# A change to a kernel

A Trainium2 kernel in Tile for eight cores. Each change is traced through the code before it is run; then its result is given, and at the end why.

## The inputs

From the reference program:

~~~python
D_MODEL = 1024
BATCH = 1
SEQ = 256
DEPTH = 2
N_MIXERS = 2
A_HEADS = 8
A_HEAD_DIM = D_MODEL // A_HEADS
MOBA_BLOCK = 256
MOBA_TOPK = 3
MOBA_QCHUNK = 64
R_HEADS = 4
R_QK_DIM = D_MODEL // R_HEADS
R_V_DIM = 2 * D_MODEL // R_HEADS
R_CHUNK = 128
D_FF = 4 * D_MODEL
ROPE_THETA = 10000.0
EPS = 1e-6
NEG = -1e30
N_A = (DEPTH + 1) // 2
N_R = DEPTH // 2
kernel_name = "moba_retention_hybrid_trunk"
_drawn_inputs = setup_float32
def setup_float32(seed: int = 0) -> dict:
    key = jax.random.key(0)
    ks = jax.random.split(key, 12)
    f32 = jnp.float32
    D = D_MODEL
    return {
        "x": jax.random.normal(ks[0], (BATCH, SEQ, D), f32),
        "norm_mix_g": 1.0 + 0.05 * jax.random.normal(ks[1], (DEPTH, D), f32),
        "norm_mlp_g": 1.0 + 0.05 * jax.random.normal(ks[2], (DEPTH, D), f32),
        "a_w_qkv": jax.random.normal(ks[3], (N_A, D, 3 * D), f32) * D ** -0.5,
        "a_q_gain": 1.0 + 0.05 * jax.random.normal(ks[4], (N_A, A_HEAD_DIM), f32),
        "a_k_gain": 1.0 + 0.05 * jax.random.normal(ks[5], (N_A, A_HEAD_DIM), f32),
        "a_w_o": jax.random.normal(ks[6], (N_A, D, D), f32) * D ** -0.5,
        "r_w_in": jax.random.normal(ks[7], (N_R, D, 6 * D), f32) * D ** -0.5,
        "r_w_out": jax.random.normal(ks[8], (N_R, 2 * D, D), f32) * (2 * D) ** -0.5,
        "mlp_w1": jax.random.normal(ks[9], (DEPTH, D, D_FF), f32) * D ** -0.5,
        "mlp_w2": jax.random.normal(ks[10], (DEPTH, D_FF, D), f32) * D_FF ** -0.5,
    }
def setup_float32(seed=0):
    import zlib
    import numpy as np
    out = dict(_drawn_inputs(seed))
    spreads = {}
    factors = {'a_q_gain': 4.726, 'a_k_gain': 4.112}
    for name, (base, spread) in spreads.items():
        noise = np.random.default_rng([zlib.crc32(name.encode()), seed]).standard_normal(out[name].shape)
        drawn = base * np.exp(spread * noise) if base else spread * noise
        out[name] = __import__('jax').numpy.asarray(drawn.astype(out[name].dtype))
    for name, factor in factors.items():
        out[name] = (out[name] * factor).astype(out[name].dtype)
    return out
def setup_inputs():
    return {k: jnp.asarray(v).astype(jnp.bfloat16) for k, v in setup_float32(0).items()}
~~~

## The kernel

This version passes the check below.

~~~python
import numpy as np
import ml_dtypes
import concourse.bass as bass
from concourse.libnrt import PhysicalAddress
from concourse.replica_groups import get_dma_mask_from_physical, get_hbm_peer, logical_to_physical_core_id
from concourse import mybir
F32 = mybir.dt.float32
BF = mybir.dt.bfloat16
ALU = mybir.AluOpType
ACT = mybir.ActivationFunctionType
AX = mybir.AxisListType
P = 128
C8 = ("core_a", "core_b", "hbm")
EPS = 1e-6
THETA = 10000.0
def input_shard_spec():
    return {
        "norm_mlp_g": (None, C8),
        "a_w_o": (None, None, C8),
        "r_w_out": (None, C8, None),
        "mlp_w1": (None, None, C8),
        "mlp_w2": (None, C8, None),
    }
def _tables():
    pos = np.arange(256, dtype=np.float64)
    inv = THETA ** (-np.arange(64, dtype=np.float64) / 64)
    ang = (pos[:, None] * inv[None, :]).reshape(2, P, 64).transpose(1, 0, 2)
    rope_a = np.stack([np.cos(ang), np.sin(ang)], 2)
    inv = THETA ** (-np.arange(128, dtype=np.float64) / 128)
    ang = inv[:, None] * pos[None, :]
    rope_r = np.stack([np.cos(ang), np.sin(ang)], 1)
    s = np.arange(P)[:, None]
    t = np.arange(256)[None, :]
    dec = []
    for core in range(8):
        lg = np.log1p(-(2.0 ** (-5.0 - core // 2)))
        d = np.where(t >= s, np.exp(lg * np.maximum(t - s, 0)), 0.0) / 16.0
        dec.append(d)
    dec = np.concatenate(dec, 0)
    f = lambda a: np.ascontiguousarray(a, dtype=np.float32)
    return f(rope_a), f(rope_r), f(dec)
def kernel(tc, ins, outs):
    nc = tc.nc
    out = outs[0]
    V, S, G, T, SP = nc.vector, nc.scalar, nc.gpsimd, nc.tensor, nc.sync
    rope_a_np, rope_r_np, dec_np = _tables()
    d_rope_a = nc.inline_tensor(rope_a_np, name="rope_a")
    d_rope_r = nc.inline_tensor(rope_r_np, name="rope_r")
    d_dec = nc.inline_tensor(dec_np, name="decay")
    ET = mybir.EngineType
    TT = (0, 1)
    with (
        tc.sbuf_pool(name="sb", bufs=1) as sb,
        tc.psum_pool(name="ps", bufs=1) as ps,
        tc.manual_schedule(engines={ET.PE, ET.DVE, ET.Activation, ET.Pool, ET.SP}),
    ):
        def tile(shape, dt, name):
            return sb.tile(shape, dt, name=name)
        _n = [0]
        def psum(shape, dt=F32):
            _n[0] += 1
            return ps.tile(shape, dt, name=f"ps{_n[0]}", tag="b", bufs=7)
        xt = [tile([P, 1024], BF, f"xt{t}") for t in TT]
        gin = tile([8, P], BF, "gin")
        grow = tile([P, 256], BF, "grow")
        gow = tile([4, P], BF, "gow")
        wqkv = tile([P, 3, 8, P], BF, "wqkv")
        rope_a = [tile([P, 2, 64], F32, f"rope_a{t}") for t in TT]
        x0 = tile([P, 2, P], BF, "x0")
        wo = tile([P, 8, P], BF, "wo")
        w1 = [tile([P, 8, 512], BF, f"w1_{i}") for i in range(2)]
        w2 = [tile([P, 4, 1024], BF, f"w2_{i}") for i in range(2)]
        win = tile([P, 8, 768], BF, "win")
        wout = tile([P, 2, 1024], BF, "wout")
        rope_r = tile([P, 2, 256], F32, "rope_r")
        dec = tile([P, 256], F32, "dec")
        V.memset(grow[:], 0.0)
        load = SP.dma_start
        S.dma_start(out=xt[0][:], in_=ins["x"][0, 0:P, :])
        S.dma_start(out=gin[:], in_=ins["norm_mix_g"][0].rearrange("(k c) -> k c", c=P))
        S.dma_start(out=grow[0:1, P:256], in_=ins["a_k_gain"][0:1, :])
        S.preload_act_table_set("natural_log_exp_and_others")
        G.dma_start(out=rope_a[0][:], in_=d_rope_a[:, 0, :, :])
        G.dma_start(out=grow[0:1, 0:P], in_=ins["a_q_gain"][0:1, :])
        pid = SP.partition_id()
        ident_t = tile([P, P], BF, "ident")
        G.memset(ident_t[:], 0.0)
        G.affine_select(ident_t[:], ident_t[:], [[-1, P]], ALU.not_equal, 1.0, base=0, channel_multiplier=1)
        def load_w(j):
            load(
                out=wqkv[:, j],
                in_=ins["a_w_qkv"][0, :, bass.ds(pid * P + j * 1024, P)].rearrange("(k p) c -> p k c", p=P),
            )
        load_w(1)
        load_w(0)
        load(out=rope_a[1][:], in_=d_rope_a[:, 1, :, :])
        load(out=xt[1][:], in_=ins["x"][0, P : 2 * P, :])
        load_w(2)
        wz = tile([P, 512], BF, "wz")
        V.memset(wz[:], 0.0)
        pwarm = ps.tile([P, 512], F32, name="pwarm", tag="d", bufs=1)
        def warm(n, cols=512):
            for _ in range(n):
                T.matmul(pwarm[:, 0:cols], lhsT=wz[:, 0:P], rhs=wz[:, 0:cols], start=True, stop=True)
        mhalf1 = tile([P, 1], F32, "mhalf1")
        V.memset(mhalf1[:], -0.5)
        eps_c = tile([P, 1], F32, "eps_c")
        V.memset(eps_c[:], EPS)
        lnd_c = tile([P, 1], F32, "lnd_c")
        V.memset(lnd_c[:], float(-0.5 * np.log(128.0)))
        ones_c = tile([P, 1], BF, "ones_c")
        V.memset(ones_c[:], 1.0)
        one_r = tile([P, 2, P], BF, "one_r")
        V.memset(one_r[:, 0, :], 1.0)
        V.memset(one_r[:, 1, :], -1.0)
        V.memset(gow[:], 0.0)
        ones_b = tile([P, P], BF, "ones_b")
        G.memset(ones_b[:], 1.0)
        one8 = tile([P, 8], F32, "one8")
        V.memset(one8[:], 1.0)
        mask_t = tile([P, P], BF, "maskb")
        id32 = tile([P, P], F32, "id32")
        G.memset(mask_t[:], 0.0)
        G.affine_select(mask_t[:], mask_t[:], [[-1, P]], ALU.is_ge, -1e30, base=0, channel_multiplier=1)
        G.tensor_copy(id32[:], ident_t[:])
        ident, maskb = ident_t[:], mask_t[:]
        SYNC = mybir.DependencyInfo(mybir.DependencyClass.Sync, mybir.DependencyReason.DATA)
        def after(point, items):
            for dst, src in items:
                i = load(out=dst, in_=src)
                if point is not None:
                    tc.add_manual_dep(i.ins, point.ins.name, SYNC, reason="release")
        def chunks(dst, src, step):
            return [(dst[:, a : a + step], src[:, a : a + step]) for a in range(0, dst.shape[1], step)]
        L_w1 = [chunks(w1[i], ins["mlp_w1"][i].rearrange("(k p) f -> p k f", p=P), 1) for i in range(2)]
        def halves(dst, src):
            return [
                (dst[:, k, h * 512 : (h + 1) * 512], src[:, k, h * 512 : (h + 1) * 512])
                for k in range(dst.shape[1])
                for h in range(2)
            ]
        L_w2 = [halves(w2[i], ins["mlp_w2"][i].rearrange("(k p) f -> p k f", p=P)) for i in range(2)]
        wi = ins["r_w_in"][0]
        L_win = []
        mine_off = (pid % 2) * 1024 + (pid // 2) * 256
        for j, off in enumerate([mine_off, pid * 256 + 2048, pid * 256 + 4096]):
            L_win.append(
                [
                    (
                        win[:, k : k + 2, j * 256 : (j + 1) * 256],
                        wi[k * P : (k + 2) * P, bass.ds(off, 256)].rearrange("(k p) c -> p k c", p=P),
                    )
                    for k in (0, 2, 4, 6)
                ]
            )
        L_rope = [(rope_r[:], d_rope_r[:, :, :])]
        L_dec = [(dec[:], d_dec[bass.ds(pid * P, P), :])]
        L_wout = halves(wout, ins["r_w_out"][0].rearrange("(k p) f -> p k f", p=P))
        L_wo = chunks(wo, ins["a_w_o"][0].rearrange("(k p) c -> p k c", p=P), 4)
        L_gow = [
            (gow[0:2, :], ins["norm_mlp_g"][:, :]),
            (gow[2:3, :], ins["norm_mix_g"][1:2, bass.ds(pid * P, P)]),
            (x0[:], ins["x"][0, :, bass.ds(pid * P, P)].rearrange("(t p) c -> p t c", p=P)),
        ]
        after(None, L_gow + L_wo + L_w1[0][0:6])
        og = [tile([P, 2, 8, 64], BF, f"og{t}") for t in TT]
        xg = [[tile([P, 8, P] if i == 1 else [P, 2, 8, 64], BF, f"xg{i}{t}") for t in TT] for i in range(3)]
        U2 = [slice(0, 64), slice(64, 128)]
        rg = [[tile([P, 8, P], BF, f"rg{i}{t}") for t in TT] for i in range(3)]
        sg = [[tile([P, 8], F32, f"sg{i}{t}") for t in TT] for i in range(3)]
        yg = [tile([P, 8], F32, f"yg{t}") for t in TT]
        fg = [tile([P, 8, P], BF, "fg0")]
        rh = [tile([P, 8, 64], BF, f"rh{h}") for h in range(2)]
        fh = [tile([P, 8, 64], BF, f"fh{h}") for h in range(2)]
        xo = tile([P, 2, 64], F32, "xo")
        rg[2].pop()
        qk = [tile([P, 2, 2, P], BF, f"qk{t}") for t in TT]
        recv = og + sum(xg, []) + sum(rg, []) + sum(sg, []) + yg + fg[0:1] + rh + qk + fh + [xo]
        with tc.collective(
            replica_groups=[list(range(8))], shared_outs=[b[:] for b in recv], sems=len(recv) + 3 + 8
        ) as cc:
            sem = {id(b): cc.sems[i] for i, b in enumerate(recv)}
            def gather(dst, src):
                pat = "R p f -> S p R f" if len(dst.shape) == 3 else "R p f -> S p (R f)"
                n = cc.remote_dma_broadcast_einops(dst[:], src, remote_sem=sem[id(dst)], repeat=pat)
                cc.wait_inc(sem[id(dst)], n, acquire=[dst[:]])
            sem_u = {id(b): cc.sems[len(recv) + 3 + i] for i, b in enumerate(og + sum(xg, []))}
            def gather_u(dst, u, src):
                m = (sem if u == 0 else sem_u)[id(dst)]
                d = dst[:, u] if len(dst.shape) == 4 else dst[:, :, U2[u]]
                n = cc.remote_dma_broadcast_einops(d, src, remote_sem=m, repeat="R p f -> S p R f")
                cc.wait_inc(m, n, acquire=[d])
            def a2a(dst, src):
                n = cc.remote_dma_broadcast_einops(
                    dst[:], src, remote_sem=sem[id(dst)], rearrange="R p S f -> S p R f"
                )
                cc.wait_inc(sem[id(dst)], n, acquire=[dst[:]])
            def pair_exchange(t, src):
                m, done = sem[id(qk[t])], cc.sems[len(recv) + t]
                for arm in tc.SwitchCoreId([ET.Pool], n=128):
                    peer = get_hbm_peer(arm.pa)
                    dst = qk[t][:, arm.logical % 2]
                    cc.remote_dma_fused(
                        [
                            bass.RemoteDMATransfer(
                                dma_engine_mask=peer.peer_dma_mask,
                                src=src,
                                dsts=[
                                    bass.Dst(dst, rid=arm.pa.rid, pnc=arm.pa.pnc, write_sem=m.sem),
                                    bass.Dst(dst, rid=peer.peer_routing_id, pnc=peer.peer_pid, write_sem=m.sem),
                                ],
                            )
                        ],
                        local_sem=done,
                    )
                cc.wait_inc(m, 2 * 16, acquire=[qk[t][:]])
                cc.wait_inc(done, 16, acquire_for_writing=[src])
            def spread(src):
                m, done = sem[id(xo)], cc.sems[len(recv) + 2]
                for arm in tc.SwitchCoreId([ET.Pool], n=512):
                    rank = arm.logical % 8
                    chip = [
                        PhysicalAddress.from_phys(
                            logical_to_physical_core_id(arm.logical - rank + r, arm.node_id_4), node_id=arm.node_id_4
                        )
                        for r in range(8)
                    ]
                    masks = [[get_dma_mask_from_physical(a.phys, b.phys) for b in chip] for a in chip]
                    for c in range(2):
                        r = 2 * (rank % 4) + c
                        cc.remote_dma(
                            xo[:, rank // 4], src[:, 64 * c : 64 * c + 64], remote_sem=m,
                            pid=chip[r].pnc, routing_id=chip[r].rid, dma_engine_mask=masks[rank][r], local_sem=done,
                        )
                    sent = sum(bin(masks[rank][2 * (rank % 4) + c]).count("1") for c in range(2))
                    got = sum(bin(masks[o][rank]).count("1") for o in (rank // 2, 4 + rank // 2))
                    cc.wait_inc(m, got, acquire=[xo[:]])
                    cc.wait_inc(done, sent, acquire_for_writing=[src])
            gb = tile([P, 2, 2, P], F32, "gb")
            ctab = tile([P, 2, 2, P], F32, "ctab")
            stab = tile([P, 2, 2, P], F32, "stab")
            def gain_rows():
                pg = psum([P, 2, 2, P])
                g2 = grow[:].rearrange("p (j c) -> p j c", j=2)
                T.matmul(pg[:, :, 0, :], lhsT=one_r[:, 0, :], rhs=g2, start=True, stop=True)
                T.matmul(pg[:, :, 1, 0:64], lhsT=one_r[:, 1, :], rhs=g2[:, :, 64:128], start=True, stop=True)
                T.matmul(pg[:, :, 1, 64:128], lhsT=one_r[:, 0, :], rhs=g2[:, :, 0:64], start=True, stop=True)
                for j in (1, 0):
                    S.copy(gb[:, j], pg[:, j])
            def rope_table(E, t, j, v):
                tab = (ctab, stab)[v][:, j, t].rearrange("p (h c) -> p h c", h=2)
                E.tensor_tensor(
                    tab,
                    rope_a[t][:, v].unsqueeze(1).broadcast_to([P, 2, 64]),
                    gb[:, j, v].rearrange("p (h c) -> p h c", h=2),
                    ALU.mult,
                )
            g0T = tile([P, 8], F32, "g0T")
            hT = [tile([P, 8, P], BF, f"hT{t}") for t in TT]
            msx = [tile([P, 1], F32, f"msx{t}") for t in TT]
            rsx = [tile([P, 1], F32, f"rsx{t}") for t in TT]
            epx = [tile([P, 1], F32, f"epx{t}") for t in TT]
            def gain0():
                pg = psum([P, 8], BF)
                T.transpose(pg[:], gin[:], ident[0:8, 0:8])
                V.tensor_copy(g0T[:], pg[:])
            def xT_mm(t, nv):
                pa = psum([P, nv, P], BF)
                pb = psum([P, 8 - nv, P], BF)
                for k in range(8):
                    T.transpose(pa[:, k, :] if k < nv else pb[:, k - nv, :], xt[t][:, k * P : (k + 1) * P], ident)
                return pa, pb
            def xT_copy(t, nv, pa, pb):
                V.tensor_tensor(
                    hT[t][:, 0:nv, :], pa[:], g0T[:, 0:nv].unsqueeze(2).broadcast_to([P, nv, P]), ALU.mult
                )
                for k in range(nv, 8):
                    S.activation(hT[t][:, k, :], pb[:, k - nv, :], ACT.Copy, scale=g0T[:, k : k + 1])
            junk = [tile([P, 1024], BF, f"junk{t}") for t in TT]
            mhalf = tile([P, 2], F32, "mhalf")
            def xstat0():
                S.activation(junk[0][:], xt[0][:], ACT.Square, scale=1.0 / 32.0, accum_out=msx[0][:])
            def xstat1(h):
                c = slice(h * 512, (h + 1) * 512)
                if h == 0:
                    S.activation(
                        junk[1][:, c], xt[1][:, c], ACT.Square, scale=1.0 / 32.0, accum_out=mhalf[:, 0:1]
                    )
                else:
                    V.scalar_tensor_tensor(
                        junk[1][:, c], xt[1][:, c], 1.0 / 1024.0, xt[1][:, c], ALU.mult, ALU.mult,
                        accum_out=mhalf[:, 1:2],
                    )
            def xsum1():
                G.tensor_tensor(msx[1][:], mhalf[:, 0:1], mhalf[:, 1:2], ALU.add)
            def xeps(t):
                G.tensor_scalar(epx[t][:], msx[t][:], EPS, EPS, ALU.add, ALU.mult)
            def xrstd(t):
                if t == 1:
                    G.tensor_scalar(rsx[t][:], msx[t][:], EPS, None, ALU.add)
                    G.tensor_tensor(rsx[t][:], rsx[t][:], mhalf1[:], ALU.pow)
                    return
                S.activation(rsx[t][:], msx[t][:], ACT.Ln, bias=eps_c[:])
                S.activation(rsx[t][:], rsx[t][:], ACT.Exp, scale=-0.5)
            qT = [tile([P, P], BF, f"qT{t}") for t in TT]
            kT = [tile([P, P], BF, f"kT{t}") for t in TT]
            vv = [tile([P, P], BF, f"vv{t}") for t in TT]
            def qkv_mm(t, j):
                u = psum([P, P])
                for k in range(8):
                    T.matmul(u[:], lhsT=hT[t][:, k, :], rhs=wqkv[:, j, k], start=k == 0, stop=k == 7)
                return u
            def sumsq(u, t, j):
                nm = f"{t}{j}"
                ms = tile([P, 1], F32, "msq" + nm)
                jk = tile([P, P], BF, "jkq" + nm)
                S.activation(jk[:], u[:], ACT.Square, scale=P ** -0.5, accum_out=ms[:])
                return ms
            def fac_ln(ms, t):
                S.activation(ms[:], ms[:], ACT.Ln, bias=epx[t][:])
            def fac_exp(ms, t, j):
                f = tile([P, 1], F32, f"fqk{t}{j}")
                S.activation(f[:], ms[:], ACT.Exp, scale=-0.5, bias=lnd_c[:] if j == 0 else 0.0)
                return f
            ra = [[tile([P, P], F32, f"ra{t}{j}") for j in range(2)] for t in TT]
            rb = [[tile([P, P], F32, f"rb{t}{j}") for j in range(2)] for t in TT]
            rr = [[tile([P, P], BF, f"rr{t}{j}") for j in range(2)] for t in TT]
            def rope_mul(u, t, j, part):
                a, b, M = ra[t][j], rb[t][j], ALU.mult
                if part == 0:
                    V.tensor_tensor(a[:], u[:], ctab[:, j, t], M)
                else:
                    V.tensor_tensor(b[:, 0:64], u[:, 64:128], stab[:, j, t, 0:64], M)
                    V.tensor_tensor(b[:, 64:128], u[:, 0:64], stab[:, j, t, 64:128], M)
            def rope_add(t, j):
                dst = rr[t][0] if j == 0 else ra[t][1]
                V.tensor_tensor(dst[:], ra[t][j][:], rb[t][j][:], ALU.add)
            def rope(u, t, j):
                rope_mul(u, t, j, 0)
                rope_mul(u, t, j, 1)
                rope_add(t, j)
            def k_scale(t, f):
                S.activation(rr[t][1][:], ra[t][1][:], ACT.Copy, scale=f[:])
            def to_T(src):
                pt = psum([P, P], BF)
                T.transpose(pt[:], src[:], ident)
                return pt
            def v_scale(t, u):
                S.activation(vv[t][:], u[:], ACT.Copy, scale=rsx[t][:])
            def scores(t):
                n = (t + 1) * P
                pS = psum([P, n])
                for s in range(t + 1):
                    T.matmul(pS[:, s * P : (s + 1) * P], lhsT=qT[t][:], rhs=kT[s][:], start=True, stop=s < t)
                T.matmul(pS[:, t * P : n], lhsT=ident, rhs=maskb, start=False, stop=True)
                return pS
            def row_max(t, pS, fq):
                nm = tile([P, 1], F32, f"nm{t}")
                V.reduce_max(nm[:], pS[:], axis=AX.X, negate=True)
                V.tensor_tensor(nm[:], nm[:], fq[:], ALU.mult)
                return nm
            def exps(t, pS, nm, fq):
                pr = tile([P, (t + 1) * P], BF, f"pr{t}")
                sm = tile([P, 1], F32, f"sm{t}")
                S.activation(pr[:], pS[:], ACT.Exp, bias=nm[:], scale=fq[:], accum_out=sm[:])
                return pr, sm
            def norm_p(t, pr, sm):
                V.reciprocal(sm[:], sm[:])
                V.tensor_scalar(pr[:], pr[:], sm[:], None, ALU.mult)
            def probs_T(t, pr):
                pt = psum([P, t + 1, P], BF)
                for s in range(t + 1):
                    T.transpose(pt[:, s, :], pr[:, s * P : (s + 1) * P], ident)
                return pt
            def probs_copy(t, pt):
                pT = tile([P, t + 1, P], BF, f"pT{t}")
                V.tensor_copy(pT[:], pt[:])
                return pT
            def attn_out(t, pT):
                po = [psum([P, 64]) for _ in U2]
                for u, c in enumerate(U2):
                    for s in range(t + 1):
                        T.matmul(po[u][:], lhsT=vv[s][:], rhs=pT[:, s, c], start=s == 0, stop=s == t)
                for u in range(2):
                    ob = tile([P, 64], BF, f"ob{t}{u}")
                    i = V.tensor_copy(ob[:], po[u][:])
                    gather_u(og[t], u, ob[:])
                return i
            gT = tile([P, 4], F32, "gT")
            xres = [[tile([P, P], F32, f"xr{i}{t}") for t in TT] for i in range(4)]
            xgo = [[tile([P, P], F32, f"xgo{i}{t}") for t in TT] for i in range(3)]
            def gcol(i):
                j = (0, 2, 1)[i]
                return gT[:, j : j + 1]
            def residual_mm():
                pg = psum([P, 4], BF)
                T.transpose(pg[:], gow[:], ident[0:4, 0:4])
                S.copy(gT[:], pg[:])
                px = psum([P, 2, P], BF)
                for t in TT:
                    T.transpose(px[:, t, :], x0[:, t, :], ident)
                return px
            def residual_copy(t, px):
                S.copy(xres[0][t][:], px[:, t, :])
            def residual_gain(t, px):
                if t == 0:
                    S.activation(xgo[0][0][:], px[:, 0, :], ACT.Copy, scale=gcol(0))
                else:
                    G.tensor_scalar(xgo[0][t][:], xres[0][t][:], gcol(0), None, ALU.mult)
            rs1 = [tile([P, 1], F32, f"rs1{t}") for t in TT]
            epy = [tile([P, 1], F32, f"epy{t}") for t in TT]
            rs2 = [[tile([P, 1], F32, f"rq{i}{t}") for t in TT] for i in range(3)]
            ss_ = {}
            def advance_send(i, t, u, pacc):
                xs = tile([P, 64], BF, f"xs{i}{t}{u}")
                p = V.scalar_tensor_tensor(xs[:], pacc, gcol(i), xgo[i][t][:, U2[u]], ALU.mult, ALU.add)
                gather_u(xg[i][t], u, xs[:])
                return p
            def advance(i, t, pacc, between=None, defer=False, sent=False):
                p = None
                for u in range(2):
                    if not sent:
                        p = advance_send(i, t, u, pacc[u])
                if between:
                    between()
                def rest():
                    for u, c in enumerate(U2):
                        V.tensor_tensor(xres[i + 1][t][:, c], pacc[u], xres[i][t][:, c], ALU.add)
                    sq = tile([P, P], BF, f"sq{i}{t}")
                    S.activation(sq[:], xres[i + 1][t][:], ACT.Square, scale=1.0 / 32.0)
                    ss_[i, t] = sq
                if defer:
                    return p, rest
                rest()
                return p
            def send_stat(i, t):
                pss = psum([P, 1])
                T.matmul(pss[:], lhsT=ss_[i, t][:], rhs=ones_c[:], start=True, stop=True)
                ss = tile([P, 1], F32, f"ss{i}{t}")
                p = V.tensor_copy(ss[:], pss[:])
                gather(sg[i][t], ss[:])
                if i < 2:
                    V.tensor_scalar(xgo[i + 1][t][:], xres[i + 1][t][:], gcol(i + 1), None, ALU.mult)
                return p
            def stat(i, t):
                jk = tile([P, 8], F32, f"jst{i}{t}")
                ms = tile([P, 1], F32, f"mst{i}{t}")
                V.scalar_tensor_tensor(jk[:], sg[i][t][:], EPS / 8.0, one8[:], ALU.add, ALU.mult, accum_out=ms[:])
                V.reciprocal(rs2[i][t][:], ms[:])
                if i == 1:
                    V.tensor_scalar(rs1[t][:], ms[:], 4.0, None, ALU.mult)
                    G.tensor_tensor(rs1[t][:], rs1[t][:], mhalf1[:], ALU.pow)
                    V.tensor_scalar(epy[t][:], ms[:], EPS, None, ALU.mult)
            def wo_u(t, u):
                pa = psum([P, 64])
                for h in range(8):
                    T.matmul(pa[:], lhsT=wo[:, h, :], rhs=og[t][:, u, h, :], start=h == 0, stop=h == 7)
                return pa[:]
            def wo_mm(t):
                return [wo_u(t, u) for u in range(2)]
            def partial_mm(i, t, wk, lhs, scale, between=None, at=4, dve=(1, 3)):
                nk = len(lhs)
                pb = tile([P, 8, P], BF, f"pb{i}{t}")
                py = [psum([P, 2, P]) for _ in range(4)]
                for k0 in range(0, nk, 2):
                    for n in range(4):
                        if between and 2 * k0 + n == at:
                            between()
                        for k in range(k0, min(k0 + 2, nk)):
                            T.matmul(
                                py[n][:], lhsT=lhs[k], rhs=wk[:, k, n * 256 : (n + 1) * 256],
                                start=k == 0, stop=k == nk - 1,
                            )
                for n in range(4):
                    dst = pb[:, n * 2 : (n + 1) * 2, :]
                    if n not in dve:
                        S.activation(dst, py[n][:], ACT.Copy, scale=scale)
                    elif isinstance(scale, float):
                        p = V.tensor_copy(dst, py[n][:])
                    else:
                        p = V.tensor_scalar(dst, py[n][:], scale, None, ALU.mult)
                a2a(rg[i][t], pb[:])
                return p
            def partial_halves(wk, lhs, scale):
                py = [[psum([P, 4, 64]) for _ in range(2)] for _ in range(2)]
                for k0 in (0, 2):
                    for h in range(2):
                        for g in range(2):
                            for k in (k0, k0 + 1):
                                w = wk[:, k, 512 * h : 512 * h + 512].rearrange("p (s c) -> p s c", s=8)
                                T.matmul(
                                    py[h][g][:], lhsT=lhs[k],
                                    rhs=w[:, 4 * g : 4 * g + 4, :],
                                    start=k == 0, stop=k == 3,
                                )
                for h in range(2):
                    pb = tile([P, 8, 64], BF, f"pbh{h}")
                    S.activation(pb[:, 0:4, :], py[h][0][:], ACT.Copy, scale=scale)
                    p = V.tensor_scalar(pb[:, 4:8, :], py[h][1][:], scale, None, ALU.mult)
                    a2a(rh[h], pb[:])
                return p
            def reduce_T(i, t):
                pr_ = [psum([P, 64]) for _ in U2]
                order = (0, 1, 4, 5, 6, 7, 2, 3)
                for u, c in enumerate(U2):
                    for r in order:
                        w = dF[t][:, r // 2, c] if i == 1 else ident[:, c]
                        T.matmul(pr_[u][:], lhsT=rg[i][t][:, r, :], rhs=w, start=r == 0, stop=r == 3)
                return [a[:] for a in pr_]
            def up_mm(l, i, t, h, between=None):
                pu = psum([P, 2, P])
                for m in range(2):
                    if m == 1 and between:
                        between()
                    c = (2 * h + m) * P
                    for u, cu in enumerate(U2):
                        for k in range(8):
                            T.matmul(
                                pu[:, m, cu], lhsT=w1[l][:, k, c : c + P], rhs=xg[i][t][:, u, k, :],
                                start=k == 0, stop=k == 7,
                            )
                return pu
            def mlp_up_u(l, i, t, between=None, mid=None):
                pu = [psum([P, 2, P]) for _ in range(2)]
                for u, cu in enumerate(U2):
                    if u == 1 and between:
                        between()
                    for m in range(4):
                        if u == 0 and m == 2 and mid:
                            mid()
                        for k in range(8):
                            T.matmul(
                                pu[m // 2][:, m % 2, cu], lhsT=w1[l][:, k, m * P : (m + 1) * P],
                                rhs=xg[i][t][:, u, k, :], start=k == 0, stop=k == 7,
                            )
                return up_act(l, t, 0, pu[0]) + up_act(l, t, 1, pu[1])
            def up_act(l, t, h, pu):
                r = tile([P, 2, P], BF, f"r{l}{t}{h}")
                a = tile([P, 2, P], BF, f"a{l}{t}{h}")
                S.activation(r[:], pu[:], ACT.Relu)
                V.tensor_tensor(a[:], r[:], r[:], ALU.mult)
                return [a[:, 0, :], a[:, 1, :]]
            def mlp_up_h(l, i, t, h, between=None):
                return up_act(l, t, h, up_mm(l, i, t, h, between))
            def mlp_up(l, i, t):
                return mlp_up_h(l, i, t, 0) + mlp_up_h(l, i, t, 1)
            vr = [tile([P, 256], BF, f"vr{t}") for t in TT]
            def ret_mine(t, between=None, before_rope=None, mid_rope=None):
                tok = slice(t * P, (t + 1) * P)
                A = tile([P, 2, P], F32, f"rrA{t}")
                B = tile([P, 2, P], F32, f"rrB{t}")
                mk = tile([P, 2, P], BF, f"mk{t}")
                pq = [psum([P, P]) for _ in range(2)]
                cos, sin = rope_r[:, 0, tok], rope_r[:, 1, tok]
                for h in range(2):
                    if h == 1 and between:
                        between()
                    for u, cu in enumerate(U2):
                        for k in range(8):
                            T.matmul(
                                pq[h][:, cu], lhsT=win[:, k, h * P : (h + 1) * P], rhs=xg[1][t][:, k, cu],
                                start=k == 0, stop=k == 7,
                            )
                    if h == 0 and before_rope:
                        before_rope()
                    V.tensor_tensor(A[:, h, :], pq[h][:], cos, ALU.mult)
                    if h == 0:
                        V.tensor_tensor(B[:, 1, :], pq[0][:], sin, ALU.mult)
                        if mid_rope:
                            mid_rope()
                    else:
                        V.scalar_tensor_tensor(B[:, 0, :], pq[1][:], -1.0, sin, ALU.mult, ALU.mult)
                V.tensor_tensor(mk[:], A[:], B[:], ALU.add)
                pair_exchange(t, mk[:])
            def ret_v(t, between=None, at=4):
                pv = psum([P, 256])
                for k in range(8):
                    if k == at and between:
                        between()
                    T.matmul(pv[:], lhsT=xg[1][t][:, k, :], rhs=win[:, k, 256:512], start=k == 0, stop=k == 7)
                S.copy(vr[t][:], pv[:])
            RS = [tile([P, P], F32, f"RS{t}") for t in TT]
            dF = [tile([P, 4, P], BF, f"dF{t}") for t in TT]
            def ret_rs(t):
                dg = tile([P, P], BF, f"dg{t}")
                S.activation(dg[:], ident, ACT.Copy, scale=rs1[t][:])
                return dg
            def ret_rs_bc(t, dg):
                pr_ = psum([P, P])
                T.matmul(pr_[:], lhsT=ones_b[:], rhs=dg[:], start=True, stop=True)
                S.copy(RS[t][:], pr_[:])
            def ret_g_mm(t):
                pg = psum([P, 2, P])
                for m in range(2):
                    for k in range(8):
                        T.matmul(
                            pg[:, m, :], lhsT=win[:, k, 512 + m * P : 512 + (m + 1) * P], rhs=xg[1][t][:, k, :],
                            start=k == 0, stop=k == 7,
                        )
                return pg
            def ret_tanh(t, pg):
                th = tile([P, 2, P], F32, f"th{t}")
                gs = tile([P, 2, P], F32, f"gs{t}")
                V.tensor_tensor(gs[:], pg[:], RS[t][:].unsqueeze(1).broadcast_to([P, 2, P]), ALU.mult)
                S.activation(th[:], gs[:], ACT.Tanh)
                return gs, th
            def ret_silu(t, gs, th):
                V.scalar_tensor_tensor(gs[:], th[:], 1.0, gs[:], ALU.add, ALU.mult)
                return gs
            PTs = {}
            def ret_S(t):
                for s in range(t + 1):
                    pS = psum([P, P])
                    for h in range(2):
                        T.matmul(pS[:], lhsT=qk[s][:, 1, h, :], rhs=qk[t][:, 0, h, :], start=h == 0, stop=h == 1)
                    b = tile([P, P], BF, f"PT{t}{s}")
                    d = dec[:, (t - s) * P : (t - s + 1) * P]
                    V.scalar_tensor_tensor(b[:], pS[:], rs2[1][s][:], d, ALU.mult, ALU.mult)
                    PTs[t, s] = b
            def ret_Y(t):
                py = psum([P, 2, P])
                for e in range(2):
                    for s in range(t + 1):
                        T.matmul(
                            py[:, e, :], lhsT=vr[s][:, e * P : (e + 1) * P], rhs=PTs[t, s][:],
                            start=s == 0, stop=s == t,
                        )
                return py
            def ret_ysq(t, py):
                sq = tile([P, 2, P], BF, f"ysq{t}")
                return sq, S.activation(sq[:], py[:], ACT.Square, scale=512 ** -0.5)
            def ret_ystat(t, sq):
                ss = tile([P, 1], F32, f"yss{t}")
                pss = psum([P, 1])
                for e in range(2):
                    T.matmul(pss[:], lhsT=sq[:, e, :], rhs=ones_c[:], start=e == 0, stop=e == 1)
                V.tensor_copy(ss[:], pss[:])
                gather(yg[t], ss[:])
            def ret_z(t, py, gs):
                z = tile([P, 2, P], BF, f"z{t}")
                V.tensor_tensor(z[:], py[:], gs[:], ALU.mult)
                return [z[:, 0, :], z[:, 1, :]]
            def ret_F(t):
                ms = tile([P, 4], F32, f"msy{t}")
                F_ = tile([P, 4], F32, f"F{t}")
                y2 = yg[t][:].rearrange("p (h c) -> p h c", c=2)
                V.scalar_tensor_tensor(ms[:], y2[:, :, 0], epy[t][:], y2[:, :, 1], ALU.add, ALU.add)
                G.tensor_tensor(F_[:], ms[:], mhalf1[:].broadcast_to([P, 4]), ALU.pow)
                return F_
            def ret_dF(t, F_):
                for h in range(4):
                    if h < 2:
                        S.activation(dF[t][:, h, :], ident, ACT.Copy, scale=F_[:, h : h + 1])
                    else:
                        V.tensor_scalar(dF[t][:, h, :], ident, F_[:, h : h + 1], None, ALU.mult)
            xtok = [tile([P, P], F32, f"xtok{t}") for t in TT]
            def final_prep(t):
                px = psum([P, P])
                T.transpose(px[:], xres[3][t][:], id32[:])
                S.copy(xtok[t][:], px[:])
            def final(t):
                pr_ = psum([P, P])
                for r in range(8):
                    T.matmul(pr_[:], lhsT=ident, rhs=rg[2][t][:, r, :], start=r == 0, stop=r == 7)
                fb = tile([P, P], BF, f"fb{t}")
                V.tensor_tensor(fb[:], pr_[:], xtok[t][:], ALU.add)
                gather(fg[t], fb[:])
            def final_half(h):
                pr_ = psum([P, 64])
                for r in range(8):
                    T.matmul(pr_[:], lhsT=ident, rhs=rh[h][:, r, :], start=r == 0, stop=r == 7)
                fb = tile([P, 64], BF, f"fbh{h}")
                V.tensor_tensor(fb[:], pr_[:], xo[:, h, :], ALU.add)
                gather(fh[h], fb[:])
            def store(t, point):
                i = SP.dma_start(
                    out=out[0, t * P : (t + 1) * P, :].rearrange("p (r f) -> p r f", r=8), in_=fg[t][:]
                )
                if point is not None:
                    tc.add_manual_dep(i.ins, point.ins.name, SYNC, reason="release")
            def store_half(h):
                SP.dma_start(
                    out=out[0, P : 2 * P, 512 * h : 512 * h + 512].rearrange("p (r f) -> p r f", r=8), in_=fh[h][:]
                )
            warm(5)
            gain0()
            xstat0()
            xT_copy(0, 6, *xT_mm(0, 6))
            xeps(0)
            gain_rows()
            rope_table(G, 0, 1, 0)
            rope_table(V, 0, 1, 1)
            rope_table(G, 0, 0, 0)
            rope_table(G, 0, 0, 1)
            warm(1)
            k0 = qkv_mm(0, 1)
            ms = sumsq(k0, 0, 1)
            rope(k0, 0, 1)
            fac_ln(ms, 0)
            f = fac_exp(ms, 0, 1)
            xrstd(0)
            k_scale(0, f)
            for j in (1, 0):
                for v in range(2):
                    rope_table(G, 1, j, v)
            warm(2)
            q0 = qkv_mm(0, 0)
            rope(q0, 0, 0)
            ms = sumsq(q0, 0, 0)
            px1 = xT_mm(1, 7)
            ktp = to_T(rr[0][1])
            S.copy(kT[0][:], ktp[:])
            fac_ln(ms, 0)
            qtp = to_T(rr[0][0])
            S.copy(qT[0][:], qtp[:])
            fq0 = fac_exp(ms, 0, 0)
            xT_copy(1, 7, *px1)
            xstat1(0)
            warm(1)
            pS0 = scores(0)
            nm0 = row_max(0, pS0, fq0)
            k1 = qkv_mm(1, 1)
            xstat1(1)
            p0 = exps(0, pS0, nm0, fq0)
            v0 = qkv_mm(0, 2)
            ms1 = sumsq(k1, 1, 1)
            xsum1()
            xeps(1)
            v_scale(0, v0)
            q1 = qkv_mm(1, 0)
            norm_p(0, *p0)
            mq1 = sumsq(q1, 1, 0)
            fac_ln(ms1, 1)
            f = fac_exp(ms1, 1, 1)
            rope_mul(k1, 1, 1, 0)
            rope_mul(k1, 1, 1, 1)
            pt0 = probs_T(0, p0[0])
            pT0 = probs_copy(0, pt0)
            v1 = qkv_mm(1, 2)
            rope_add(1, 1)
            k_scale(1, f)
            rope_mul(q1, 1, 0, 0)
            after(attn_out(0, pT0), L_w1[0][6:8] + L_w2[0][0:1])
            rope_mul(q1, 1, 0, 1)
            rope_add(1, 0)
            xrstd(1)
            px = residual_mm()
            residual_gain(0, px)
            warm(2)
            ktp = to_T(rr[1][1])
            S.copy(kT[1][:], ktp[:])
            warm(1)
            qtp = to_T(rr[1][0])
            S.copy(qT[1][:], qtp[:])
            fac_ln(mq1, 1)
            fq1 = fac_exp(mq1, 1, 0)
            residual_copy(0, px)
            residual_copy(1, px)
            pa = [wo_u(0, 0)]
            pS1 = scores(1)
            pa.append(wo_u(0, 1))
            after(advance_send(0, 0, 0, pa[0]), L_w2[0][1:3])
            nm1 = row_max(1, pS1, fq1)
            after(advance_send(0, 0, 1, pa[1]), L_w2[0][3:6])
            residual_gain(1, px)
            v_scale(1, v1)
            p1 = exps(1, pS1, nm1, fq1)
            S.preload_act_table_set("exp_and_others")
            advance(0, 0, pa, lambda: norm_p(1, *p1), sent=True)
            warm(4)
            pT1 = []
            def probs1():
                pT1.append(probs_copy(1, probs_T(1, p1[0])))
            def attn1():
                after(attn_out(1, pT1[0]), L_w2[0][6:8] + L_win[0][0:2])
            a0 = mlp_up_u(0, 0, 0, attn1, probs1)
            send_stat(0, 0)
            def wo1():
                after(advance(0, 1, wo_mm(1)), L_win[0][2:4] + L_win[2][0:1])
                stat(0, 0)
            p = partial_mm(0, 0, w2[0], a0, rs2[0][0][:], wo1, 1)
            send_stat(0, 1)
            after(p, L_rope + L_win[2][1:4])
            a1 = mlp_up_u(0, 0, 1)
            after(advance(1, 0, reduce_T(0, 0)), L_win[1])
            stat(0, 1)
            after(
                partial_mm(
                    0, 1, w2[0], a1, rs2[0][1][:], lambda: after(send_stat(1, 0), L_dec)
                ),
                [],
            )
            stat(1, 0)
            ret_mine(0)
            dg = ret_rs(0)
            g0 = ret_g_mm(0)
            ret_rs_bc(0, dg)
            g0 = ret_tanh(0, g0)
            after(advance(1, 1, reduce_T(0, 1)), L_wout + L_w1[1][0:3])
            gs0 = ret_silu(0, *g0)
            ret_v(0, lambda: ret_S(0), 6)
            send_stat(1, 1)
            sq0, i = ret_ysq(0, ret_Y(0))
            after(i, L_w1[1][3:7])
            z0 = ret_z(0, ret_Y(0), gs0)
            fb_ = []
            ret_mine(1, None, lambda: (ret_ystat(0, sq0), stat(1, 1)), lambda: fb_.append(ret_F(0)))
            dg = ret_rs(1)
            after(partial_mm(1, 0, wout, z0, 1.0, dve=(1,)), L_w1[1][7:8] + L_w2[1][0:4])
            ret_dF(0, fb_[0])
            g1 = ret_g_mm(1)
            ret_rs_bc(1, dg)
            g1 = ret_tanh(1, g1)
            ret_v(1, lambda: ret_S(1), 3)
            gs1 = ret_silu(1, *g1)
            p, rest = advance(2, 0, reduce_T(1, 0), defer=True)
            after(p, L_w2[1][4:5])
            z1 = ret_z(1, ret_Y(1), gs1)
            sq1, i = ret_ysq(1, ret_Y(1))
            after(i, L_w2[1][5:8])
            warm(1)
            rest()
            partial_mm(1, 1, wout, z1, 1.0, lambda: ret_ystat(1, sq1), 1)
            F1 = ret_F(1)
            i = mlp_up_h(1, 2, 0, 0)
            pu = up_mm(1, 2, 0, 1, lambda: send_stat(2, 0))
            ret_dF(1, F1)
            i = i + up_act(1, 0, 1, pu)
            stat(2, 0)
            partial_mm(2, 0, w2[1], i, rs2[2][0][:], lambda: advance(2, 1, reduce_T(1, 1)), 0)
            final_prep(0)
            final_prep(1)
            send_stat(2, 1)
            i = mlp_up(1, 2, 1)
            spread(xtok[1][:])
            stat(2, 1)
            p = partial_halves(w2[1], i, rs2[2][1][:])
            final(0)
            store(0, p)
            final_half(0)
            final_half(1)
            for h in range(2):
                store_half(h)
~~~

## The check

Each version is built for the chip and then run in the instruction-level simulator with its race detector on. The run must end, and the outputs must be finite and agree with the reference within bounds. A version can fail by a data race, a semaphore race, a deadlock, NaN or inf, wrong values, a read of memory that it has not written, or a refusal by the build. The simulator fills memory that was never written with NaN and refuses most reads of bytes that still belong to an earlier tile. Tile gives a tile its slot at its first write; tiles of one tag take their slots in the order in which the code first writes them, while other ready work may be reordered; a deadlock over slots is found when the kernel is built. The race detector takes semaphore waits and drains, with what follows from them, as order. Queue order serves between TensorE's matmuls and transposes, except in the row-tile case below; on another engine it does not order a compute instruction's write after an earlier compute instruction's read, whatever the distance. It also counts as data races, when nothing orders them, two engines on one PSUM bank and 32-partition quadrant, reads included; two matmuls from different row tiles of one tiling mode into one bank and quadrant; and two Pool instructions in which different Q7 cores both read or both write the same 16 partitions, the cores being counted from each operand's start partition. A wait on an engine's compute instruction covers its earlier compute instructions. Most reads of SBUF or PSUM bytes last written under another tensor's name are refused, padding included.

## Change 1, to the kernel above

~~~diff
--- before.py
+++ after.py
@@ -29,24 +29,17 @@
     inv = THETA ** (-np.arange(128, dtype=np.float64) / 128)
     ang = inv[:, None] * pos[None, :]
     rope_r = np.stack([np.cos(ang), np.sin(ang)], 1)
-    s = np.arange(P)[:, None]
-    t = np.arange(256)[None, :]
-    dec = []
-    for core in range(8):
-        lg = np.log1p(-(2.0 ** (-5.0 - core // 2)))
-        d = np.where(t >= s, np.exp(lg * np.maximum(t - s, 0)), 0.0) / 16.0
-        dec.append(d)
-    dec = np.concatenate(dec, 0)
+    lg = np.repeat(np.log1p(-(2.0 ** (-5.0 - np.arange(8) // 2))), P)[:, None]
     f = lambda a: np.ascontiguousarray(a, dtype=np.float32)
-    return f(rope_a), f(rope_r), f(dec)
+    return f(rope_a), f(rope_r), f(lg)
 def kernel(tc, ins, outs):
     nc = tc.nc
     out = outs[0]
     V, S, G, T, SP = nc.vector, nc.scalar, nc.gpsimd, nc.tensor, nc.sync
-    rope_a_np, rope_r_np, dec_np = _tables()
+    rope_a_np, rope_r_np, lg_np = _tables()
     d_rope_a = nc.inline_tensor(rope_a_np, name="rope_a")
     d_rope_r = nc.inline_tensor(rope_r_np, name="rope_r")
-    d_dec = nc.inline_tensor(dec_np, name="decay")
+    d_lg = nc.inline_tensor(lg_np, name="log_decay")
     ET = mybir.EngineType
     TT = (0, 1)
     with (
@@ -74,6 +67,8 @@
         wout = tile([P, 2, 1024], BF, "wout")
         rope_r = tile([P, 2, 256], F32, "rope_r")
         dec = tile([P, 256], F32, "dec")
+        age = tile([P, 256], F32, "age")
+        lg = tile([P, 1], F32, "lg")
         V.memset(grow[:], 0.0)
         load = SP.dma_start
         S.dma_start(out=xt[0][:], in_=ins["x"][0, 0:P, :])
@@ -108,6 +103,8 @@
         V.memset(eps_c[:], EPS)
         lnd_c = tile([P, 1], F32, "lnd_c")
         V.memset(lnd_c[:], float(-0.5 * np.log(128.0)))
+        ln16_c = tile([P, 1], F32, "ln16_c")
+        V.memset(ln16_c[:], float(-np.log(16.0)))
         ones_c = tile([P, 1], BF, "ones_c")
         V.memset(ones_c[:], 1.0)
         one_r = tile([P, 2, P], BF, "one_r")
@@ -154,11 +151,11 @@
                 ]
             )
         L_rope = [(rope_r[:], d_rope_r[:, :, :])]
-        L_dec = [(dec[:], d_dec[bass.ds(pid * P, P), :])]
         L_wout = halves(wout, ins["r_w_out"][0].rearrange("(k p) f -> p k f", p=P))
         L_wo = chunks(wo, ins["a_w_o"][0].rearrange("(k p) c -> p k c", p=P), 4)
         L_gow = [
             (gow[0:2, :], ins["norm_mlp_g"][:, :]),
+            (lg[:], d_lg[bass.ds(pid * P, P), :]),
             (gow[2:3, :], ins["norm_mix_g"][1:2, bass.ds(pid * P, P)]),
             (x0[:], ins["x"][0, :, bass.ds(pid * P, P)].rearrange("(t p) c -> p t c", p=P)),
         ]
@@ -544,6 +541,11 @@
                 return up_act(l, t, h, up_mm(l, i, t, h, between))
             def mlp_up(l, i, t):
                 return mlp_up_h(l, i, t, 0) + mlp_up_h(l, i, t, 1)
+            def ages():
+                G.iota(age[:], [[1, 256]], base=0, channel_multiplier=-1, allow_small_or_imprecise_dtypes=True)
+                G.affine_select(age[:], age[:], [[1, 256]], ALU.is_ge, 1e6, base=0, channel_multiplier=-1)
+            def decay():
+                S.activation(dec[:], age[:], ACT.Exp, scale=lg[:], bias=ln16_c[:])
             vr = [tile([P, 256], BF, f"vr{t}") for t in TT]
             def ret_mine(t, between=None, before_rope=None, mid_rope=None):
                 tok = slice(t * P, (t + 1) * P)
@@ -589,15 +591,23 @@
                 pr_ = psum([P, P])
                 T.matmul(pr_[:], lhsT=ones_b[:], rhs=dg[:], start=True, stop=True)
                 S.copy(RS[t][:], pr_[:])
-            def ret_g_mm(t):
+            def ret_g_mm(t, between=None, at=12):
                 pg = psum([P, 2, P])
                 for m in range(2):
                     for k in range(8):
+                        if between and 8 * m + k == at:
+                            between()
                         T.matmul(
                             pg[:, m, :], lhsT=win[:, k, 512 + m * P : 512 + (m + 1) * P], rhs=xg[1][t][:, k, :],
                             start=k == 0, stop=k == 7,
                         )
                 return pg
+            def ret_g_part(t, pg, m):
+                for k in range(8):
+                    T.matmul(
+                        pg[:, m, :], lhsT=win[:, k, 512 + m * P : 512 + (m + 1) * P], rhs=xg[1][t][:, k, :],
+                        start=k == 0, stop=k == 7,
+                    )
             def ret_tanh(t, pg):
                 th = tile([P, 2, P], F32, f"th{t}")
                 gs = tile([P, 2, P], F32, f"gs{t}")
@@ -703,6 +713,7 @@
             for j in (1, 0):
                 for v in range(2):
                     rope_table(G, 1, j, v)
+            ages()
             warm(2)
             q0 = qkv_mm(0, 0)
             rope(q0, 0, 0)
@@ -776,47 +787,51 @@
             a0 = mlp_up_u(0, 0, 0, attn1, probs1)
             send_stat(0, 0)
             def wo1():
-                after(advance(0, 1, wo_mm(1)), L_win[0][2:4] + L_win[2][0:1])
+                after(advance(0, 1, wo_mm(1)), L_win[0][2:4] + L_win[1][0:1])
                 stat(0, 0)
             p = partial_mm(0, 0, w2[0], a0, rs2[0][0][:], wo1, 1)
             send_stat(0, 1)
-            after(p, L_rope + L_win[2][1:4])
+            after(p, L_rope + L_win[1][1:4])
+            decay()
             a1 = mlp_up_u(0, 0, 1)
-            after(advance(1, 0, reduce_T(0, 0)), L_win[1])
+            after(advance(1, 0, reduce_T(0, 0)), L_win[2])
             stat(0, 1)
             after(
-                partial_mm(
-                    0, 1, w2[0], a1, rs2[0][1][:], lambda: after(send_stat(1, 0), L_dec)
-                ),
-                [],
+                partial_mm(0, 1, w2[0], a1, rs2[0][1][:], lambda: send_stat(1, 0)),
+                L_wout[0:2],
             )
             stat(1, 0)
             ret_mine(0)
             dg = ret_rs(0)
-            g0 = ret_g_mm(0)
+            ret_v(0)
             ret_rs_bc(0, dg)
+            p, rest = advance(1, 1, reduce_T(0, 1), defer=True)
+            after(p, L_wout[2:4] + L_w1[1][0:3])
+            g0 = ret_g_mm(0, lambda: ret_S(0), 11)
+            rest()
             g0 = ret_tanh(0, g0)
-            after(advance(1, 1, reduce_T(0, 1)), L_wout + L_w1[1][0:3])
+            py0 = ret_Y(0)
+            sq0, i = ret_ysq(0, py0)
+            after(i, L_w1[1][3:8])
             gs0 = ret_silu(0, *g0)
-            ret_v(0, lambda: ret_S(0), 6)
-            send_stat(1, 1)
-            sq0, i = ret_ysq(0, ret_Y(0))
-            after(i, L_w1[1][3:7])
-            z0 = ret_z(0, ret_Y(0), gs0)
-            fb_ = []
-            ret_mine(1, None, lambda: (ret_ystat(0, sq0), stat(1, 1)), lambda: fb_.append(ret_F(0)))
+            z0 = ret_z(0, py0, gs0)
+            ret_mine(1, lambda: send_stat(1, 1), lambda: ret_ystat(0, sq0), lambda: stat(1, 1))
+            F0 = ret_F(0)
             dg = ret_rs(1)
-            after(partial_mm(1, 0, wout, z0, 1.0, dve=(1,)), L_w1[1][7:8] + L_w2[1][0:4])
-            ret_dF(0, fb_[0])
-            g1 = ret_g_mm(1)
+            g1 = psum([P, 2, P])
+            ret_g_part(1, g1, 0)
+            after(partial_mm(1, 0, wout, z0, 1.0, dve=(1,)), L_w2[1][0:4])
+            ret_dF(0, F0)
+            ret_g_part(1, g1, 1)
             ret_rs_bc(1, dg)
             g1 = ret_tanh(1, g1)
             ret_v(1, lambda: ret_S(1), 3)
             gs1 = ret_silu(1, *g1)
             p, rest = advance(2, 0, reduce_T(1, 0), defer=True)
             after(p, L_w2[1][4:5])
-            z1 = ret_z(1, ret_Y(1), gs1)
-            sq1, i = ret_ysq(1, ret_Y(1))
+            py1 = ret_Y(1)
+            z1 = ret_z(1, py1, gs1)
+            sq1, i = ret_ysq(1, py1)
             after(i, L_w2[1][5:8])
             warm(1)
             rest()
~~~

### Trace

1. The hunks, in the diff's order.
- `_tables` returns `lg` of shape [1024, 1] in place of the decay table; the inline tensor becomes `d_lg`.
- New SBUF tiles `age` [128, 256] F32, `lg` [128, 1] and `ln16_c` [128, 1], the last with a V memset.
- `L_dec` goes; `L_gow` gains the `lg` load.
- `ages()` (two Pool instructions) and `decay()` (one ScalarE Exp) are new.
- `ret_g_mm` gains a `between` hook; `ret_g_part` is new.
- `ages()` is called after the t=1 rope tables, `decay()` after the first `partial_mm`.
- `L_win[1]` and `L_win[2]` swap release points; the `L_wout` and `L_w1[1]` slices move.
- Retention is reordered: `ret_v(0)` precedes `ret_g_mm(0)`, `advance(1, 1)` is deferred, `ret_Y` runs once per t, and the callbacks of `ret_mine(1)` change. PSUM tag "b" and tiles `sg[1][1]`, `yg[0]` are involved.

2. Is the decay the same? `np.arange(8) // 2` gives 0,0,1,1,2,2,3,3, and `repeat` by 128 gives rows 128·core to 128·core+127, which `bass.ds(pid * P, P)` selects. The iota gives t − s. `affine_select` keeps t − s where it is ≥ 0, otherwise 1e6, by the same convention that makes `mask_t` keep 0 where p − i ≥ 0. Exp of lg·age − ln 16 is the old value divided by 16. At the fill, the smallest |lg| is about 0.0039, so the argument is near −3900 and Exp gives 0. No inf arises. This closes on values.

3. Are the operands of `decay()` legal and written? `age` is written by Pool, `lg` by the SP load through `L_gow`, and `ln16_c` by V.memset, each under its own name and earlier in the code. The Trainium skill's ScalarE page describes scale and bias as immediates or [128,1] per-partition pointers, so both are legal. The active set is the one from `S.preload_act_table_set("exp_and_others")`, which contains exp. `ages()` has both Pool instructions on all 128 partitions, so each core rereads only its own 16. `iota` is an ordinary Pool operation into SBUF.

4. Are all weights still loaded before use? `L_win[0]` goes as 0:2 and 2:4; `L_win[1]` as 0:1 and 1:4; `L_win[2]` whole. `halves(wout)` has 2·2 = 4 items: 0:2 and 2:4. `L_w1[1]` has 8: 0:3 and 3:8. `L_w2[1]` goes 0:4, 4:5, 5:8. Every item is issued once, before its matmuls. `ret_v(0)` now needs columns 256:512, which is `L_win[1]`, issued earlier than before. Closed.

5. Does tag "b" with seven slots run into a cycle? First writes from `partial_mm(0, 1)`: four py (a–d), pss (e), pq0, pq1 (f, g), pv (h), the rs broadcast (i), reduce_T (j, k), pg (l), the score pS (m), py0 (n). Seven before h comes a, before i b, before l e, before m f, before n g; all have their last reads earlier in the code. Next come pq0 (o), the ystat pss (p), the send_stat pss (q), pq1 (r), g1 (s), four py (t–w), the rs broadcast (x). Tile q follows j by seven, and j's last read is in `rest()`, before `ret_mine(1)`. Tile g1 has five allocations after it before `ret_tanh` reads it; the seventh is not reached. No cycle.

6. Does the hook inside `ret_g_mm` spoil an accumulation? At 8·m + k = 11, m = 1 and k = 3, so `pg[:, 1, :]` is open while `ret_S(0)` writes its own tile, in another bank. The Trainium skill's PSUM page confines a first matmul's clearing to its own bank, so pg's bits stay. In `ret_g_part` the m = 0 group is finished before m = 1 starts; only bits are cleared, not data. Closed.

7. `py0` is now read by S (`ret_ysq`) and V (`ret_z`). Could these collide on one bank? Both name the same tile, and the framework serializes two engines on one bank within a tensor. `py1` has the same pair in the opposite order. Closed.

8. The callbacks of `ret_mine(1)`: `ret_mine(1, lambda: send_stat(1, 1), lambda: ret_ystat(0, sq0), lambda: stat(1, 1))`. By position, between = send_stat, before_rope = ret_ystat, mid_rope = stat. When does each run?
- Trip h = 0: `if h == 1 and between` is false. The matmuls into pq[0] follow. `before_rope()` sends the y statistic. V writes A[:, 0] and B[:, 1]. Then `mid_rope()` runs `stat(1, 1)`.
- Trip h = 1: `between()` runs `send_stat(1, 1)`, then the matmuls into pq[1].
So `stat(1, 1)` comes before `send_stat(1, 1)`.

9. What does `stat(1, 1)` read? `V.scalar_tensor_tensor(jk[:], sg[i][t][:], EPS / 8.0, one8[:], ...)` reads `sg[1][1]`. The only writer of that buffer is `gather(sg[i][t], ss[:])` in `send_stat(1, 1)`, with its `cc.wait_inc(..., acquire=[dst[:]])`. Is there an earlier call? The removed lines include the standalone `send_stat(1, 1)` after `ret_v(0, ...)`; the only remaining one is the callback. `sg[1][1]` is a distinct bufs=1 tile with its own name, never memset, so nothing has filled it.

10. Could the other cores' broadcasts arrive before the read? Each core's `send_stat(1, 1)` has its `V.tensor_copy(ss[:], pss[:])` behind that core's own `stat(1, 1)` in the Vector order. All cores run the same code, so the read comes about when no core has sent. No wait stands before the read, since the semaphore wait is acquired in the later gather. An early arrival from a skewed core would be an unordered remote write, hence also a race, but that needs skew. The result feeds `rs2[1][1]`, `rs1[1]` and `epy[1]`; NaN there would spread into `ret_rs(1)` and `ret_S(1)`.

11. `F0 = ret_F(0)` follows `ret_ystat(0, sq0)`, so `yg[0]` is gathered before its read. `ss_[1, 1]` is set by `rest()` before `send_stat(1, 1)`. Those two orders hold.

12. Weighing: the decay, loads, slots and banks close. The `sg[1][1]` read precedes its only producer in the code itself, so it is certain on every schedule. The first thing met is a read of bytes no one has written; NaN downstream and a race with the remote writes are its consequences or alternatives. The forecast is a failure as a read of never-written memory.

Verdict before the run: it reads memory that it has not written, or goes out of bounds (chance of passing: 3 in 100).

### Result

The version read memory that it had not written, or went out of bounds.

~~~text
concourse.bass_interp.WorkerFailure: Worker process crashed during simulation: 3 (exit code 1), 4 (exit code 1), 5 (exit code 1), 6 (exit code 1), 7 (exit code 1)
Worker 3 raised RuntimeError: Attempt to read data for sbuf tensor sg11_198 (id: 54) accessed memory that's uninitialized
(The other workers' errors are in this exception's `raised`, and on stderr.)
~~~

## Trying a fix

Steps 8 to 10 found this fault: `sg11` in worker 3's message is the buffer `sg[1][1]`, read by `stat(1, 1)` before its gather. The repair must place that read after all of `ret_mine(1, ...)`, still ahead of `ret_rs(1)`; the `send_stat(1, 1)` hook stays.

~~~diff
--- before.py
+++ after.py
@@ -816,5 +816,6 @@
             gs0 = ret_silu(0, *g0)
             z0 = ret_z(0, py0, gs0)
-            ret_mine(1, lambda: send_stat(1, 1), lambda: ret_ystat(0, sq0), lambda: stat(1, 1))
+            ret_mine(1, lambda: send_stat(1, 1), lambda: ret_ystat(0, sq0))
+            stat(1, 1)
             F0 = ret_F(0)
             dg = ret_rs(1)
~~~

The gather into `sg[1][1]` and its declared count now precede the read, so Vector waits for all eight senders. `rs1[1]`, `rs2[1][1]` and `epy[1]` are still produced before their readers. `stat` allocates no PSUM, so the first-write order of tag "b" is unchanged. Each core sends before it waits, which excludes a cycle between cores. The remaining risk is a second fault in the reordered retention or the decay, hidden until now. Chance of passing: 90 in 100.

The patched version passed the check.

The run confirms that the read now follows its gather; the patched version was not run on a chip. The patch cures the fault. The cause's "must place that read after all of `ret_mine(1, ...)`" is too strong: it need only follow the `send_stat(1, 1)` hook, so a later place inside the `h == 1` trip would serve. It gives up `stat(1, 1)` between the rope products and leaves `mid_rope` unused.

## Why change 1 failed

The settled rule is that `cc.wait_inc`, as `gather` calls it, executes nothing itself; later accesses to its `acquire=` buffers wait for the count, and one earlier in the code does not. In the earlier passing kernel, the standalone `send_stat(1, 1)` ahead of `ret_mine(1, ...)` protected the read.

A chip would be harmed too (not run): the code reads bytes not yet sent, and `rs2[1][1]`, `rs1[1]` and `epy[1]` are computed from them.

The trace in hindsight. The forecast was right. Steps 8 and 9 decided it.

Step 10 overstates with "the read comes about when no core has sent". Nothing orders a core's read against its peers' sends, so a core running ahead may have sent; the next sentences concede this as skew. What holds on every schedule is narrower: this core's own column is unwritten, because its send follows its read. That still supports step 12's certainty.

One phrase of step 2 is also wrong: it calls the Exp "the old value divided by 16", but the old table already held the `/ 16.0`, so the Exp equals the old table value. The failing run ended before its outputs were compared, so it does not test step 2's values, but the patched version keeps those lines and passed. It also keeps the order of tiles in step 5, since `stat` takes no PSUM tile.

To carry over. When callbacks are moved between hooks of a helper, write out the order in which the helper calls them, which need not follow the argument order, and check that each gather is traced before the read of its receive buffer.
